# A change to a kernel

A Trainium2 kernel in Tile. Each change is traced through the code before it is run; then its result is given, and at the end why.

## The inputs

From the reference program:

~~~python
D_MODEL = 1024
BATCH = 1
SEQ = 256
DEPTH = 1
POOL_WINDOWS = (2, 4, 8, 16)
POOL_GROUPS = len(POOL_WINDOWS)
POOL_WIDTH = D_MODEL // 2
POOL_GROUP_DIM = POOL_WIDTH // POOL_GROUPS
ATTN_HEADS = 8
HEAD_DIM = 64
ATTN_WIDTH = ATTN_HEADS * HEAD_DIM
MOBA_BLOCK = 256
MOBA_TOPK = 3
MOBA_Q_CHUNK = 64
ROPE_THETA = 500000.0
ROT_DIM = HEAD_DIM // 4
N_BRANCHES = 2
IN_PROJ_WIDTH = POOL_WIDTH + 3 * ATTN_WIDTH + N_BRANCHES * D_MODEL
PEER_HEADS = 8
PEER_NKEYS = 128
PEER_EXPERTS = PEER_NKEYS * PEER_NKEYS
PEER_QDIM = 256
PEER_HALF = PEER_QDIM // 2
PEER_TOPK = 16
PEER_TOKEN_CHUNK = 128
EPS = 1e-6
NEG = -1e30
CHUNK = 64
N_HEADS_A = 8
N_HEADS_B = 8
D_A = N_HEADS_A * HEAD_DIM
D_B = N_HEADS_B * HEAD_DIM
D_MIX = D_A + D_B
N_LEFT_CHUNKS = 8
BAND_CHUNKS = N_LEFT_CHUNKS + 1
REL_CLIP = 128
Q_BLOCK = 128
D_FF = 2816
CONV_WIDTH = 3
LN_EPS = 1e-5
DEEPNORM_ALPHA = (2.0 * DEPTH) ** 0.25
DEEPNORM_BETA = (8.0 * DEPTH) ** -0.25
PROJ_COLS = 3 * D_A + N_HEADS_A + 3 * D_B
def setup_inputs(seed=0):
    out = dict(first_inputs(seed))
    for name, value in second_inputs(seed + 1).items():
        if name != "x":
            out[name + "_2"] = value
    return out
def setup_inputs(seed=0):
    import zlib
    import numpy as np
    out = dict(_drawn_inputs(seed))
    spreads = {}
    factors = {'b_ada': 4.549,
     'norm_mix_g': 8.0,
     'pool_scale': 3.049,
     'norm_ffn_g': 18.483,
     'norm_final_g': 2.731,
     'b_forget_2': 37.784,
     'rel_bias_2': 3.541,
     'ln1_b_2': 2.828,
     'conv_b_2': 6.493,
     'ln2_b_2': 2.839}
    for name, (base, spread) in spreads.items():
        noise = np.random.default_rng([zlib.crc32(name.encode()), seed]).standard_normal(out[name].shape)
        drawn = base * np.exp(spread * noise) if base else spread * noise
        out[name] = __import__('jax').numpy.asarray(drawn.astype(out[name].dtype))
    for name, factor in factors.items():
        out[name] = (out[name] * factor).astype(out[name].dtype)
    return out
~~~

## The kernel

This version passes the check below. Parts that the changes do not touch are left out, as marked.

~~~python
from contextlib import ExitStack
import concourse.bass as bass
import concourse.tile as tile
from concourse import mybir
from concourse._compat import with_exitstack
F32 = mybir.dt.float32
F32R = mybir.dt.float32r
I32 = mybir.dt.int32
U32 = mybir.dt.uint32
AF = mybir.ActivationFunctionType
OP = mybir.AluOpType
AX = mybir.AxisListType
T, D = 256, 1024
KC = D // 128
NKEY = 128
NH, K = 8, 16
BIG = 1e30
EPS = 1e-6
LN_EPS = 1e-5
ALPHA = 2.0 ** 0.25
D_FF = 2816
FC = D_FF // 128
class Weights:
    def __init__(self, nc, pool, blocks, raw_ahead, split_ahead):
        self.nc, self.pool, self.blocks = nc, pool, blocks
        self.raw_ahead, self.split_ahead = raw_ahead, split_ahead
        self.raw, self.parts, self.ring, self.n_raw, self.n_split = {}, {}, set(), 0, 0
        self.limit, self.queue = len(blocks), nc.sync
    def _tile(self, i, tag, dt, bufs):
        a, b = self.blocks[i][1]
        t = self.pool.tile([128, 1056], dt, tag=tag, name=tag, bufs=bufs)
        return t[:, :a * b].rearrange("p (a b) -> p a b", a=a)
    def _split(self, i):
        raw = self.raw[i]
        if not self.blocks[i][2]:
            self.parts[i] = raw
            return
        hi = self._tile(i, "hi", F32R, self.split_ahead)
        lo = self._tile(i, "lo", F32R, self.split_ahead)
        self.nc.scalar.copy(hi, raw)
        self.nc.vector.tensor_tensor(lo, raw, hi.bitcast(F32), op=OP.subtract)
        self.parts[i] = (hi, lo)
        self.ring.discard(i)
    def place(self, i, t):
        a, b = self.blocks[i][1]
        self.raw[i] = t[:, :a * b].rearrange("p (a b) -> p a b", a=a)
        self.queue.dma_start(self.raw[i], self.blocks[i][0])
    def prefetch(self, upto=None):
        upto = min(len(self.blocks) if upto is None else upto, self.limit)
        while self.n_raw < upto and (self.n_raw in self.raw or len(self.ring) < self.raw_ahead):
            i = self.n_raw
            if i not in self.raw:
                self.raw[i] = self._tile(i, "raw", F32, self.raw_ahead)
                self.queue.dma_start(self.raw[i], self.blocks[i][0])
                self.ring.add(i)
            self.n_raw += 1
    def ensure(self, first, upto):
        self.ring = {i for i in self.ring if i >= first}
        self.prefetch()
        while self.n_split < min(upto, self.n_raw):
            self._split(self.n_split)
            self.n_split += 1
            self.prefetch()
    def get(self, i, ahead=None):
        self.ensure(i, i + (ahead or self.split_ahead))
        return self.parts.pop(i)
class Steps:
    def __init__(self, *gens):
        self.gens = list(gens)
    def run(self, n=1):
        for _ in range(n):
            while self.gens:
                try:
                    next(self.gens[0])
                    break
                except StopIteration:
                    self.gens.pop(0)
    def drain(self):
        while self.gens:
            self.run()
@with_exitstack
def fused_blocks_kernel(ctx: ExitStack, tc: tile.TileContext, a, out: bass.AP):
    nc = tc.nc
    ctx.enter_context(tc.manual_schedule())
    const = ctx.enter_context(tc.tile_pool(name="const", bufs=1))
    big = ctx.enter_context(tc.tile_pool(name="big", bufs=1))
    wpool = ctx.enter_context(tc.tile_pool(name="wpool", bufs=1))
    ps = ctx.enter_context(tc.tile_pool(name="ps", bufs=1, space=bass.MemoryType.PSUM))
    def slot(tag, name, dt=F32):
        return big.tile([128, 2048], dt, tag=tag, name=name)
    def slot3(tag, name, a_, dt=F32):
        return slot(tag, name, dt).rearrange("p (a b) -> p a b", a=a_)
    mm_pool = []
    def open_mm():
        mm_es = ExitStack()
        mm_pool[:] = [mm_es, mm_es.enter_context(tc.tile_pool(name="mm", bufs=2, space=bass.MemoryType.PSUM))]
    def close_mm():
        mm_pool[0].close()
    def mm_tile():
        return mm_pool[1].tile([128, 512], F32, tag="mm", name="mm")
    def aux_tile(name="aux"):
        return ps.tile([128, 512], F32, tag="aux", name=name, bufs=2)
    def mm3(o, lh, ll, rh, rl, first, last):
        nc.tensor.matmul(o, lh, rh, start=first, stop=False)
        nc.tensor.matmul(o, lh, rl, start=False, stop=False)
        nc.tensor.matmul(o, ll, rh, start=False, stop=last)
    def split(hi, lo, src):
        nc.scalar.copy(hi, src)
        nc.vector.tensor_tensor(lo, src, hi.bitcast(F32), op=OP.subtract)
    blocks, W = [], {}
    def block(src, shape, do_split=True):
        blocks.append((src, shape, do_split))
        return len(blocks) - 1
    def cols(key, w, c0, n):
        src = w[:, c0:c0 + n].rearrange("(k p) f -> p k f", p=128)
        W[key] = [block(src[:, k:k + 4], (4, n)) for k in range(0, w.shape[0] // 128, 4)]
    def add_dot(n):
        W["dot", n] = block(a["w_ada_t"][n * 128:(n + 1) * 128].rearrange("p (o f) -> p o f", o=1), (1, 1024), False)
    def add_ada(g, kc, half):
        c0 = g * 2048 + half * 1024
        W["ada", g, kc, half] = block(a["w_ada"][0][kc * 128:(kc + 1) * 128, c0:c0 + 1024]
                                      .rearrange("p (o f) -> p o f", o=2), (2, 512), False)
    def in_block(j, g):
        src = a["w_in"][0][g * 512:(g + 1) * 512, j * 256:(j + 1) * 256].rearrange("(k p) f -> p k f", p=128)
        W.setdefault(("in", j), []).append(block(src, (4, 256)))
    FIRST = (2, 3, 4, 5)
    for g in range(2):
        for kc in range(4 * g, 4 * g + 4):
            add_dot(8 + kc)
            add_dot(kc)
        for j in FIRST:
            in_block(j, g)
    later = [(g, kc, half) for g in (1, 2) for kc in range(KC) for half in range(2)]
    for j in (6, 7, 0, 1, 8, 9, 10, 11, 12, 13, 14, 15):
        for g in range(2):
            in_block(j, g)
            add_ada(*later.pop(0))
    for j in range(4):
        for key, name in (("bp", "w_branch_pool"), ("ba", "w_branch_attn")):
            cols((key, j), a[name][0], j * 256, 256)
            add_ada(*later.pop(0))
    for j in range(4):
        cols(("out", j), a["w_out"][0], j * 256, 256)
    for j in range(8):
        cols(("wq", j), a["peer_wq"][0], j * 256, 256)
    in2_order = [1544, 2056, 2568, 1800, 2312, 2824, 256, 768, 1280, 0, 512, 1024]
    for c0 in in2_order:
        cols(("in2", c0), a["w_in_2"][0], c0, 264 if c0 == 1280 else 256)
    w_out2 = a["w_out_2"][0].rearrange("(k p) f -> p k f", p=128)
    for g in (1, 0):
        for j in range(4):
            W["out2", g, j] = block(w_out2[:, 4 * g:4 * g + 4, j * 256:(j + 1) * 256], (4, 256))
    w_up, w_down = a["w_up_2"][0], a["w_down_2"][0]
    for j in range(FC // 2 + 1):
        if j < FC // 2:
            cols(("up", j, 0), w_up, j * 256, 256)
            cols(("up", j, 1), w_up, D_FF + j * 256, 256)
        if j > 0:
            for kc in (2 * j - 2, 2 * j - 1):
                W["down", kc] = block(w_down[kc * 128:(kc + 1) * 128].rearrange("p (o f) -> p o f", o=1), (1, 1024))
    ws = Weights(nc, wpool, blocks, 7, 4)
    wq_blocks = [i for j in range(8) for i in W["wq", j]]
    def place(tag, first):
        t = slot3(tag, "wq" + tag, 2)
        for n in range(2):
            ws.place(wq_blocks[first + n], t[:, n])
    side, ada_side = [Steps()], [Steps()]
    def ends(outs, i, kc, n):
        return kc == 0 and i == 0, kc == n - 1 and i == len(outs) - 1
    def token_major(key, acts, outs, steps=(1, 1), shared=True):
        n = len(W[key]) * 4
        for g, i in enumerate(W[key]):
            w = ws.get(i)
            for t, o in enumerate(outs):
                ts = slice(t * 128, (t + 1) * 128)
                for k in range(4):
                    kc = 4 * g + k
                    h, l = acts(kc)
                    mm3(o, h[:, ts], l[:, ts], w[0][:, k, :], w[1][:, k, :], *(ends(outs, t, kc, n) if shared else (kc == 0, kc == n - 1)))
            ada_side[0].run()
            side[0].run(steps[g])
    def feature_major(key, acts, outs, steps=(1, 1)):
        n = len(W[key]) * 4
        for g, i in enumerate(W[key]):
            w = ws.get(i)
            for f, o in enumerate(outs):
                fs = slice(f * 128, (f + 1) * 128)
                for k in range(4):
                    kc = 4 * g + k
                    h, l = acts(kc)
                    mm3(o, w[0][:, k, fs], w[1][:, k, fs], h, l, *ends(outs, f, kc, n))
            ada_side[0].run()
            side[0].run(steps[g])
    def parts(hi, lo):
        return lambda kc: (hi[:, kc, :], lo[:, kc, :])
    def halves(o):
        return [o[:, 0:256], o[:, 256:512]]
    def pair3(o):
        return o.rearrange("p (c t) -> p c t", c=2)
    c_col = const.tile([128, 2, KC], F32, name="c_col")
    nc.sync.dma_start(c_col[:, 0], a["c_t"])
    ada_buf = slot3("A", "ada_buf", 2)
    c_all, ada_out = ada_buf[:, 0], ada_buf[:, 1]
    nc.sync.dma_start(c_all, a["c"].to_broadcast([128, D]))
    xT = slot3("B", "xT", KC)
    nc.sync.dma_start(xT, a["x_t"])
    vcol = const.tile([128, 76], F32, name="vcol")
    nc.sync.dma_start(vcol, a["cols1"])
    ws.prefetch(6)
    ident = const.tile([128, 128], F32, name="ident")
    nc.scalar.dma_start(ident, a["ident"])
    es = ExitStack()
    tmp = es.enter_context(tc.tile_pool(name="tmp1", bufs=2))
    pp = es.enter_context(tc.tile_pool(name="pp1", bufs=1, space=bass.MemoryType.PSUM))
    open_mm()
    ones = const.tile([128, 128], F32, name="ones")
    nc.vector.memset(ones, 1.0)
    eps_t = const.tile([128, 2], F32, name="eps_t")
# ... lines 219 to 223 left out
    G_MIX, P_SCALE, G_FFN, G_FIN = 48, 56, 60, 68
    modc = const.tile([128, 48], F32, name="modc")
    def square_sums(o, sq, dcs):
        for dc in dcs:
            for t in range(2):
                nc.tensor.matmul(o[:, t:t + 1], sq[:, dc, t * 128:(t + 1) * 128], ones[:, 0:1],
                                 start=dc == 0 and t == 0, stop=dc == KC - 1 and t == 1)
    def rstd_rows(o, rstd):
        nc.scalar.activation(rstd, o[:, 0:2], AF.Sqrt, bias=eps_t[:, 0:1], scale=1.0 / D)
        nc.vector.reciprocal(rstd, rstd)
        rows = o[:, 128:384]
        for t in range(2):
            nc.tensor.matmul(rows[:, t * 128:(t + 1) * 128], rstd[:, t:t + 1].to_broadcast([128, 128]), ident,
                             start=t == 0, stop=t == 1)
        return rows
    def softmax(tmp, neg):
        mn = tmp.tile([128, 2], F32, tag="mn", name="mn")
        sm = tmp.tile([128, 2], F32, tag="sm", name="sm")
        p = tmp.tile([128, 384], F32, tag="p", name="p", bufs=3)
        cs = (slice(0, 128), slice(128, 384))
        for i, s in enumerate(cs):
            nc.vector.tensor_reduce(mn[:, i:i + 1], neg[:, s], axis=AX.X, op=OP.min)
        for i, s in enumerate(cs):
            nc.scalar.activation(p[:, s], neg[:, s], AF.Exp, bias=mn[:, i:i + 1], scale=-1.0,
                                 accum_out=sm[:, i:i + 1])
        nc.vector.reciprocal(sm, sm)
        for i, s in enumerate(cs):
            nc.vector.tensor_scalar(p[:, s], p[:, s], sm[:, i:i + 1], None, op0=OP.mult)
        return p
    def attention(pp, tmp, qT, kT, v, logits, y_hi, y_lo, heads=range(8)):
        p, pts, yp = {}, {}, {}
        for i in range(8 + 3):
            if 0 <= i - 2 < 8:
                h = heads[i - 2]
                pt = pp.tile([128, 384], F32, tag="s", name="pt", bufs=2)
                for n in range(3):
                    nc.tensor.transpose(pt[:, n * 128:(n + 1) * 128], p[h][:, n * 128:(n + 1) * 128], ident)
                pts[h] = tmp.tile([128, 384], F32, tag="pts", name="pts")
                nc.scalar.copy(pts[h], pt)
            if 0 <= i - 3 < 8:
                h = heads[i - 3]
                c, b = h // 2, 64 * (h % 2)
                if b == 0:
                    yp[c] = pp.tile([128, 256], F32, tag="y", name="yp", bufs=1)
                vs, tp = slice(h * 64, (h + 1) * 64), (0, b)
                nc.tensor.matmul(yp[c][b:b + 64, 0:256], v[:, 0, vs], pts[h][:, 0:256], start=True, stop=False,
                                 tile_position=tp)
# ... lines 271 to 274 left out
            if i < 8:
                h = heads[i]
                c, b = h // 2, 64 * (h % 2)
                sc = pp.tile([128, 384], F32, tag="s", name="sc", bufs=2)
# ... lines 279 to 284 left out
                neg = tmp.tile([128, 384], F32, tag="neg", name="neg")
                logits.finish(h, neg, sc)
                p[h] = softmax(tmp, neg)
            yield
    sq = slot3("E", "sq", KC)
    rstd = const.tile([128, 2], F32, name="rstd")
    nc.scalar.activation(sq, xT, AF.Square)
    xn = slot3("F", "xn", KC)
    def mod_dot(n):
        w = ws.get(W["dot", n], 1)
        nc.vector.scalar_tensor_tensor(ada_out, w[:, 0], 1.0, c_all, op0=OP.mult, op1=OP.mult, accum_out=modc[:, n:n + 1])
    mod_row = {}
    def modulation():
        for g in (1, 2):
            mp = pp.tile([128, 512], F32, tag="o", name="mp")
            for kc in range(KC):
                for half in range(2):
                    w = ws.get(W["ada", g, kc, half])
                    for n in range(2):
                        j = 2 * half + n
                        nc.tensor.matmul(mp[32 * j:32 * j + 32, :], c_rep[:, kc, :], w[:, n, :],
                                         start=kc == 0, stop=kc == KC - 1, tile_position=(0, 32 * j))
                    if (kc, half) == (KC - 1, 1):
                        mod_row[g] = tmp.tile([128, 512], F32, tag="modrow", name="modrow", bufs=1)
                        nc.vector.tensor_copy(mod_row[g], mp)
                    if (g, kc, half) == (2, 1, 0):
                        mod_columns(1)
                    yield
    def mod_columns(g):
        mt = aux_tile("mt")
        for b in range(4):
            nc.tensor.transpose(mt[:, b * 128:(b + 1) * 128], mod_row[g][:, b * 128:(b + 1) * 128], ident)
        v = mt.rearrange("p (b j r) -> p j b r", b=4, j=4)[:, :, :, 0]
        s = slice(16 * g, 16 * g + 16)
        nc.vector.tensor_tensor(modc[:, s].rearrange("p (j b) -> p j b", j=4), v,
                                vcol[:, s].rearrange("p (j b) -> p j b", j=4), op=OP.add)
    A1 = const.tile([128, KC], F32, name="A1")
    def subtract(lo, full, hi):
        nc.vector.tensor_tensor(lo, full, hi.bitcast(F32), op=OP.subtract)
    def affine_split(his, los, fulls, srcs, scales, biases, between=None):
        last = None
        for hi, lo, f, src, scale, bias in zip(his, los, fulls, srcs, scales, biases):
            nc.scalar.activation(hi, src, AF.Identity, bias=bias, scale=scale)
            nc.vector.tensor_scalar(f, src, scale, bias, op0=OP.mult, op1=OP.add)
            if last:
                subtract(*last)
            last = (lo, f, hi)
            if between:
                next(between, None)
        subtract(*last)
    def blocks_of(t):
        return [t[:, kc, :] for kc in range(KC)]
    def columns(t, c0=0):
        return [t[:, c0 + kc:c0 + kc + 1] for kc in range(KC)]
    hh, hl = slot3("C", "hh", KC, F32R), slot3("D", "hl", KC, F32R)
    full = (tmp.tile([128, 256], F32, tag="mtmp", name="mtmp", bufs=3) for _ in range(KC))
    qk = slot3("G", "qk", 8)
    qT, kT = qk[:, 0:4, :], qk[:, 4:8, :]
    uv = slot3("H", "uv", 4)
    utok, vtok = uv[:, 0:2, :], uv[:, 2:4, :]
    h_parts = parts(hh, hl)
    qk_ps = [mm_tile(), mm_tile()] + [pp.tile([128, 512], F32, tag=tag, name="qk_ps") for tag in ("o", "y")]
    raws = {}
    def rope(j):
        rp = aux_tile("rp")
        nc.tensor.matmul(rp, rot, raws[j], start=True, stop=True)
        t = tmp.tile([128, 2, 256], F32, tag="rtmp", name="rtmp")
        nc.vector.tensor_tensor(t, pair3(rp), cs[:, 1:2, :].to_broadcast([128, 2, 256]), op=OP.mult)
        dst = qk[:, 2 * (j - 2):2 * (j - 2) + 2, :]
        nc.vector.tensor_tensor(dst, pair3(raws[j]), cs[:, 0:1, :].to_broadcast([128, 2, 256]), op=OP.mult)
        nc.vector.tensor_tensor(dst, dst, t, op=OP.add)
    for g in range(2):
        ks = slice(4 * g, 4 * g + 4)
        for kc in range(4 * g, 4 * g + 4):
            mod_dot(8 + kc)
            mod_dot(kc)
            if kc == 2:
                sq_ps = aux_tile()
                square_sums(sq_ps, sq, range(KC))
                rs = rstd_rows(sq_ps, rstd)
            if kc in (3, 4):
                nc.vector.tensor_tensor(xn[:, ks], xT[:, ks], rs[:, None, :].to_broadcast([128, 4, 256]), op=OP.mult)
        for c0 in (4 * g, 8 + 4 * g):
            nc.vector.tensor_tensor(modc[:, c0:c0 + 4], modc[:, c0:c0 + 4], vcol[:, c0:c0 + 4], op=OP.add)
        nc.vector.scalar_tensor_tensor(A1[:, ks], modc[:, 8 + 4 * g:12 + 4 * g], 1.0,
                                       vcol[:, G_MIX + 4 * g:G_MIX + 4 * g + 4], op0=OP.add, op1=OP.mult)
        affine_split(blocks_of(hh)[ks], blocks_of(hl)[ks], full, blocks_of(xn)[ks], columns(A1)[ks], columns(modc)[ks],
                     (ws.ensure(W["in", FIRST[0]][g], W["in", FIRST[0]][g] + n) for n in (0, 1, 1, 2)))
        if g == 0:
            rot = tmp.tile([128, 128], F32, name="rot", bufs=1)
            nc.scalar.dma_start(rot, a["rot"])
            cs = tmp.tile([128, 2, 256], F32, name="cs", bufs=1)
            nc.scalar.dma_start(cs, a["rope"])
        for j, o in zip(FIRST, qk_ps):
            w = ws.get(W["in", j][g])
            for f, of in enumerate(halves(o)):
                fs = slice(f * 128, (f + 1) * 128)
                for k in range(4):
                    kc = 4 * g + k
                    mm3(of, w[0][:, k, fs], w[1][:, k, fs], *h_parts(kc), *ends(halves(o), f, kc, KC))
            if g == 1:
                if j > FIRST[0]:
                    rope(j - 1)
                raws[j] = tmp.tile([128, 512], F32, tag="qraw", name="qraw")
                nc.scalar.activation(raws[j], o, AF.Copy, scale=-0.125 if j < 4 else 1.0)
    rope(FIRST[-1])
    cmask = const.tile([128, 384], F32, name="cmask")
    nc.sync.dma_start(cmask, a["cmask"])
    band = slot("K", "band")[:, :1536].rearrange("p (g f) -> p g f", g=4)
    nc.sync.dma_start(band, a["band"])
    pw = tmp.tile([128, 4, 128], F32, name="pw", bufs=1)
    nc.sync.dma_start(pw, a["pool_w"][0].rearrange("g i o -> i g o"))
    keyT = slot3("L", "keyT", 16)
    nc.sync.dma_start(keyT, a["keys_t"])
    nc.vector.tensor_tensor(c_col[:, 0], c_col[:, 0], c_col[:, 1], op=OP.mult)
    c_rep = const.tile([128, KC, 32], F32, name="c_rep")
    nc.vector.tensor_copy(c_rep, c_col[:, 0, :, None].to_broadcast([128, KC, 32]))
    ada_side[0] = Steps(modulation())
    def token_block(j, dst):
        o = mm_tile()
        token_major(("in", j), h_parts, halves(o))
        c0 = (j % 2) * 256
        nc.scalar.copy(dst[:, :, c0:c0 + 256], pair3(o))
    token_block(6, vtok)
    token_block(7, vtok)
    class CausalLogits:
        add = None
        @staticmethod
        def finish(h, neg, sc):
            nc.vector.tensor_tensor(neg, sc, cmask, op=OP.add)
    def two_parts(tag, name):
        t = slot3(tag, name, 8, F32R)
        return t[:, 0:4, :], t[:, 4:8, :]
    yh, yl = two_parts("I", "y_moba")
    poh, pol = two_parts("J", "y_pool")
    def pool_steps():
        df = {}
        for i in range(5):
            if i > 0:
                g = i - 1
                o = aux_tile("pl2")
                nc.tensor.matmul(o[:, :256], pw[:, g, :], df[g], start=True, stop=True)
                m = tmp.tile([128, 256], F32, tag="pm", name="pm")
                nc.scalar.activation(m, o[:, :256], AF.Copy, scale=vcol[:, P_SCALE + g:P_SCALE + g + 1])
                split(poh[:, g, :], pol[:, g, :], m)
            if i < 4:
                gs = slice(i * 128, (i + 1) * 128)
                o = aux_tile("pl")
                nc.tensor.matmul(o[:, 0:256], utok[:, 0, gs], band[:, i, 0:256], start=True, stop=False)
                nc.tensor.matmul(o[:, 128:256], utok[:, 1, gs], band[:, i, 256:384], start=False, stop=True)
                df[i] = tmp.tile([128, 256], F32, tag="df", name="df")
                nc.scalar.copy(df[i], o[:, :256])
            yield
    side[0] = Steps(attention(pp, tmp, qT, kT, vtok, CausalLogits, yh, yl), pool_steps())
    token_block(0, utok)
    token_block(1, utok)
    gate = [slot3("E", "gate_p", KC), slot3("F", "gate_a", KC)]
    for j in range(8, 16):
        o = mm_tile()
        feature_major(("in", j), h_parts, halves(o))
        fc, b = (2 * (j - 8)) % 8, (j - 8) // 4
        if j == 11:
            nc.scalar.activation(gate[0][:, 0:6], gate[0][:, 0:6], AF.Sigmoid)
        nc.scalar.activation(gate[b][:, fc:fc + 2, :], pair3(o), AF.Copy if j < 11 else AF.Sigmoid)
    side[0].drain()
    warm = const.tile([128, 1], F32, name="warm")
    nc.scalar.activation(warm, eps_t[:, 0:1], AF.Sqrt)
    place("G", 2)
    place("K", 11)
    mh, ml = slot3("C", "mh", KC, F32R), slot3("D", "ml", KC, F32R)
    for j in range(4):
        m = []
        for n, (key, y) in enumerate((("bp", parts(poh, pol)), ("ba", parts(yh, yl)))):
            o = mm_tile()
            feature_major((key, j), y, halves(o))
            t = tmp.tile([128, 2, 256], F32, tag=f"m{n}", name=f"m{n}")
            nc.vector.tensor_tensor(t, pair3(o), gate[n][:, 2 * j:2 * j + 2], op=OP.mult)
            m.append(t)
        nc.vector.tensor_tensor(m[0], m[0], m[1], op=OP.add)
        split(mh[:, 2 * j:2 * j + 2, :], ml[:, 2 * j:2 * j + 2, :], m[0])
    mod_columns(2)
    A2 = const.tile([128, KC], F32, name="A2")
    nc.vector.scalar_tensor_tensor(A2, modc[:, 32:40], 1.0, vcol[:, G_FFN:G_FFN + 8], op0=OP.add, op1=OP.mult)
    place("J", 4)
    sq2 = slot3("E", "sq2", KC)
    xa = slot3("A", "xa", KC)
    sq_ps = pp.tile([128, 512], F32, tag="y", name="sq_ps2")
    for j in range(4):
        o = mm_tile()
        feature_major(("out", j), parts(mh, ml), halves(o))
        if j:
            square_sums(sq_ps, sq2, (2 * j - 2, 2 * j - 1))
        for f in range(2):
            dc = 2 * j + f
            nc.vector.scalar_tensor_tensor(xT[:, dc, :], o[:, f * 256:(f + 1) * 256], modc[:, 16 + dc:17 + dc],
                                           xT[:, dc, :], op0=OP.mult, op1=OP.add)
            nc.scalar.activation(sq2[:, dc, :], xT[:, dc, :], AF.Square)
            nc.scalar.activation(xa[:, dc, :], xT[:, dc, :], AF.Copy, scale=A2[:, dc:dc + 1])
    square_sums(sq_ps, sq2, (6, 7))
    rs = rstd_rows(sq_ps, rstd)
    h2h, h2l = slot3("C", "h2h", KC, F32R), slot3("D", "h2l", KC, F32R)
    h2T = slot3("F", "h2T", KC)
    rs_sb = tmp.tile([128, 256], F32, name="rs_sb", bufs=1)
    nc.scalar.copy(rs_sb, rs)
    shift2 = columns(modc, 24)
    def h2_rest(kc):
        nc.vector.scalar_tensor_tensor(h2l[:, kc, :], xa[:, kc, :], shift2[kc], h2h[:, kc, :].bitcast(F32),
                                       op0=OP.add, op1=OP.subtract)
    for kc in (2, 4, 6):
        nc.gpsimd.tensor_tensor(xa[:, kc, :], xa[:, kc, :], rs_sb, op=OP.mult)
    for kc in range(KC):
        if kc not in (2, 4, 6):
            nc.vector.tensor_tensor(xa[:, kc, :], xa[:, kc, :], rs, op=OP.mult)
        nc.scalar.activation(h2h[:, kc, :], xa[:, kc, :], AF.Identity, bias=shift2[kc])
        if kc:
            h2_rest(kc - 1)
    h2_rest(KC - 1)
    close_mm()
    es.close()
    es = ExitStack()
    pp = es.enter_context(tc.tile_pool(name="pp2", bufs=1, space=bass.MemoryType.PSUM))
    open_mm()
    kp = es.enter_context(tc.tile_pool(name="kp", bufs=2))
    iota16 = const.tile([128, 16], F32, name="iota16")
    nc.gpsimd.iota(iota16, pattern=[[1, 16]], base=0, channel_multiplier=0, allow_small_or_imprecise_dtypes=True)
    scores, experts, gsm = {}, {}, {}
    def queries(h):
        o = mm_tile()
        for g, i in enumerate(W["wq", h]):
            w = ws.get(i, 2 if h == 0 else None)
            for f in range(2):
                fs = slice(f * 128, (f + 1) * 128)
                for k in range(4):
                    kc = 4 * g + k
                    mm3(o[:, f * 256:(f + 1) * 256], w[0][:, k, fs], w[1][:, k, fs], h2h[:, kc, :], h2l[:, kc, :],
                        kc == 0 and f == 0, kc == KC - 1 and f == 1)
            if g == 0:
                yield
        qv = kp.tile([128, 512], F32, tag="qv", name="qv")
        nc.scalar.copy(qv, o)
        yield
        sp = aux_tile("sp")
        for t in range(2):
            for f in range(2):
                nc.tensor.matmul(sp[:, (2 * t + f) * 128:(2 * t + f + 1) * 128],
                                 qv[:, f * 256 + t * 128:f * 256 + t * 128 + 128], keyT[:, 2 * h + f, :],
                                 start=True, stop=True)
        scores[h] = kp.tile([128, 4, 128], F32, tag="scores", name="scores", bufs=8)
        nc.scalar.copy(scores[h], sp.rearrange("p (a b) -> p a b", a=4))
        yield
    def top16(vals, idx, src, scratch):
        nc.vector.max(vals[:, 0:8], src)
        nc.vector.max_index(idx[:, 0:8], vals[:, 0:8], src)
        yield
        nc.vector.match_replace(scratch, vals[:, 0:8], src, -3e38)
        nc.vector.max(vals[:, 8:16], scratch)
        nc.vector.max_index(idx[:, 8:16], vals[:, 8:16], scratch)
        yield
    def topk(t, h):
        s = scores[h][:, 2 * t:2 * t + 2]
        sv = kp.tile([128, 2, K], F32, tag="sv", name="sv")
        si = kp.tile([128, 2, K], U32, tag="si", name="si")
        cv = kp.tile([128, K], F32, tag="cv", name="cv")
        ci = kp.tile([128, K], U32, tag="ci", name="ci")
        scr = kp.tile([128, 256], F32, tag="scr", name="scr", bufs=1)
        for i in range(2):
            yield from top16(sv[:, i], si[:, i], s[:, i], scr[:, :128])
        cand = kp.tile([128, K, K], F32, tag="cand", name="cand", bufs=1)
        nc.vector.tensor_tensor(cand, sv[:, 0, :, None].to_broadcast([128, K, K]),
                                sv[:, 1, None, :].to_broadcast([128, K, K]), op=OP.add)
        flat = cand.rearrange("p a b -> p (a b)")
        sif = kp.tile([128, 2, K], F32, tag="sif", name="sif")
        nc.vector.tensor_copy(sif, si)
        rc = kp.tile([128, 2, K], U32, tag="rc", name="rc")
        rcf = kp.tile([128, 2, K], F32, tag="rcf", name="rcf")
        sel = kp.tile([128, 2, K], F32, tag="sel", name="sel")
        ex = kp.tile([128, K], I32, tag="ex", name="ex", bufs=3)
        experts[t, h] = ex
        def select(k0, n):
            ks = slice(k0, k0 + n)
            nc.vector.tensor_single_scalar(rc[:, 0, ks], ci[:, ks], 4, op=OP.logical_shift_right)
            nc.vector.tensor_single_scalar(rc[:, 1, ks], ci[:, ks], 15, op=OP.bitwise_and)
            nc.vector.tensor_copy(rcf[:, :, ks], rc[:, :, ks])
            yield
            for f in range(2):
                eq = kp.tile([128, K, K], F32, tag="eq", name="eq", bufs=1)
                e = eq[:, 0:n]
                nc.vector.tensor_tensor(e, rcf[:, f, ks, None].to_broadcast([128, n, K]),
                                        iota16[:, None, :].to_broadcast([128, n, K]), op=OP.is_equal)
                nc.vector.tensor_tensor(e, e, sif[:, f, None, :].to_broadcast([128, n, K]), op=OP.mult)
                nc.vector.tensor_reduce(sel[:, f, ks], e, axis=AX.X, op=OP.add)
                yield
            nc.vector.scalar_tensor_tensor(ex[:, ks], sel[:, 0, ks], float(NKEY), sel[:, 1, ks], op0=OP.mult, op1=OP.add)
        best = top16(cv, ci, flat, scr)
        if (t, h) == (0, 0):
            next(best)
            yield from select(0, 8)
            yield
            yield from best
            yield from select(8, 8)
        else:
            yield from best
            yield from select(0, 16)
        ng = kp.tile([128, 1], F32, tag="ng", name="ng")
        nc.vector.tensor_single_scalar(ng, cv[:, 0:1], -1.0, op=OP.mult)
        g = kp.tile([128, K], F32, tag="g", name="g", bufs=3)
        sm = kp.tile([128, 1], F32, tag="gs", name="gs")
        nc.scalar.activation(g, cv, AF.Exp, bias=ng, accum_out=sm)
        nc.vector.reciprocal(sm, sm)
        nc.vector.tensor_scalar(g, g, sm, None, op0=OP.mult)
        gsm[t, h] = g
        yield
    def token_rows(o, src, t, c0, n):
        for i in range(n):
            nc.tensor.transpose(o[:, i * 128:(i + 1) * 128], src[:, c0 + i, t * 128:(t + 1) * 128], ident)
    tags = {"u": ["E", "H", "I"], "v": ["A", "G", "J"]}
    tables = {"u": a["peer_u"][0], "v": a["peer_v"][0]}
    counts, rows = {"u": 0, "v": 0}, {}
    def gather(kind, unit, k):
        if k % 2 == 0:
            rows[kind] = slot3(tags[kind][counts[kind] % 3], kind + "rows", 2)
            counts[kind] += 1
        g = rows[kind][:, k % 2, :]
        nc.gpsimd.indirect_dma_start(out=g, out_offset=None, in_=tables[kind],
                                     in_offset=bass.IndirectOffsetOnAxis(ap=experts[unit][:, k:k + 1], axis=0))
        return g
    st = const.tile([128, 4], F32, name="st")
    def finish_tile(t, acc):
        y = slot3("F", "y_peer", 2)
        for n in range(2):
            s = slice(n * 512, (n + 1) * 512)
            x1 = aux_tile()
            token_rows(x1, xT, t, 4 * n, 4)
            nc.vector.tensor_tensor(y[:, 0, s], acc[:, s], gate2[:, s], op=OP.mult)
            nc.vector.tensor_tensor(y[:, 1, s], y[:, 0, s], x1, op=OP.add)
            nc.scalar.activation(y[:, 0, s], y[:, 1, s], AF.Square, accum_out=st[:, n:n + 1])
        nc.vector.tensor_tensor(st[:, 2:3], st[:, 0:1], st[:, 1:2], op=OP.add)
        nc.scalar.activation(st[:, 3:4], st[:, 2:3], AF.Sqrt, bias=eps_t[:, 0:1], scale=1.0 / D)
        nc.vector.reciprocal(st[:, 3:4], st[:, 3:4])
        for n in range(2):
            s = slice(n * 512, (n + 1) * 512)
            nc.vector.scalar_tensor_tensor(xin[:, t, s], y[:, 1, s], st[:, 3:4], gfin[:, s], op0=OP.mult, op1=OP.mult)
        for n in range(2):
# ... lines 628 to 633 left out
    first_in2 = W["in2", in2_order[0]][0]
    ws.limit = first_in2 + 2
    Steps(queries(0)).drain()
    for kc in range(KC):
        nc.scalar.activation(h2T[:, kc, :], xa[:, kc, :], AF.Identity, bias=shift2[kc])
    h2rows = pp.tile([128, 1024], F32, tag="h2", name="h2rows")
# ... lines 640 to 642 left out
    dot = kp.tile([128, 1024], F32, tag="dot", name="dot", bufs=1)
    more_queries = Steps(*(queries(h) for h in range(1, NH)))
    units = [(t, h) for t in range(2) for h in range(NH)]
    HK = K // 2
# ... lines 647 to 649 left out
    for n, run in enumerate(runs + [None]):
        prev = runs[n - 1] if n else None
        if run:
            unit, half = run
            after = units[n // 2 + 1] if n // 2 + 1 < len(units) else None
            if half == 0:
                act = kp.tile([128, K], F32, tag="act", name="act")
                if after and n:
                    next_topk = Steps(topk(*after))
            if n == 14:
                close_mm()
                pp_rows = es.enter_context(tc.tile_pool(name="pp_rows", bufs=1, space=bass.MemoryType.PSUM))
                h2rows_1 = pp_rows.tile([128, 1024], F32, name="h2rows_1")
# ... lines 663 to 676 left out
        if prev and prev[0][1] == 0 and prev[1] == 0:
            acc = pp.tile([128, 1024], F32, tag="acc", name="acc")
        for k in range(HK):
# ... lines 680 to 689 left out
            if prev:
                dg = kp.tile([128, 128], F32, tag="dg", name="dg", bufs=3)
                nc.scalar.activation(dg, ident, AF.Copy, scale=wgts[prev][:, k:k + 1])
                for c in range(2):
                    s = slice(c * 512, (c + 1) * 512)
                    nc.tensor.matmul(acc[:, s], dg, v[:, s], start=prev == ((prev[0][0], 0), 0) and k == 0,
                                     stop=prev == ((prev[0][0], NH - 1), 1) and k == HK - 1)
        if not run:
            ws.limit, ws.queue = len(blocks), nc.gpsimd
            ws.prefetch()
            ws.queue = nc.sync
        if run:
            if half == 1:
                next_topk.drain()
            w = kp.tile([128, HK], F32, tag="wgt", name="wgt")
            ks = slice(half * HK, (half + 1) * HK)
            nc.scalar.activation(w, act[:, ks], AF.Gelu)
            nc.vector.tensor_tensor(w, w, gsm[unit][:, ks], op=OP.mult)
# ... lines 708 to 716 left out
    pp = es.enter_context(tc.tile_pool(name="pp3", bufs=1, space=bass.MemoryType.PSUM))
    open_mm()
    fp = es.enter_context(tc.tile_pool(name="fp", bufs=2))
    def to_features(src, hi, lo, scale, bias):
        tiles = [mm_tile(), aux_tile(), mm_tile(), aux_tile()]
        for kc in range(KC):
            for t in range(2):
                nc.tensor.transpose(tiles[kc // 2][:, (kc % 2) * 256 + t * 128:(kc % 2) * 256 + (t + 1) * 128],
                                    src[:, t, kc * 128:(kc + 1) * 128], ident)
        full = (fp.tile([128, 256], F32, tag="feat", name="feat", bufs=3) for _ in range(KC))
        affine_split(blocks_of(hi), blocks_of(lo), full, [o for t in tiles for o in halves(t)], columns(scale),
                     columns(bias))
    biases = [slot(tag, "bias")[:, :1536].rearrange("p (h s) -> p h s", h=4) for tag in "AF"]
    for i in range(2):
        nc.sync.dma_start(biases[i], a["bias"][:, 4 * i:4 * i + 4])
    tri = fp.tile([128, 128], F32, name="tri", bufs=1)
    nc.sync.dma_start(tri, a["tri"])
    bfg = fp.tile([128, 8], F32, name="bfg", bufs=1)
    nc.sync.dma_start(bfg, a["b_forget_2"].to_broadcast([128, 8]))
    col2 = const.tile([128, 192], F32, name="col2")
# ... lines 737 to 745 left out
    ftok = fp.tile([128, 2, 8], F32, name="ftok", bufs=1)
    lf = fp.tile([128, 2, 8], F32, name="lf", bufs=1)
    ncum = fp.tile([128, 2, 8], F32, name="ncum", bufs=1)
    x_parts = parts(xh, xl)
    def features2(c0, dst, scale, steps=(0, 0)):
        o = mm_tile()
        feature_major(("in2", c0), x_parts, halves(o), steps)
        nc.scalar.activation(dst, pair3(o), AF.Copy, scale=scale)
    def tokens2(c0, dst, steps=(0, 0)):
        o = mm_tile()
        token_major(("in2", c0), x_parts, halves(o), steps)
        nc.scalar.copy(dst, pair3(o))
    class FoxLogits:
        @staticmethod
        def add(h, o, i):
            l0 = lf[:, 0, h:h + 1].to_broadcast([128, 128])
            if i == 0:
                nc.tensor.matmul(o, l0, tri, start=False, stop=True)
            else:
                l1 = lf[:, 1, h:h + 1].to_broadcast([128, 128])
                nc.tensor.matmul(o[:, 0:128], l0, tri, start=False, stop=False)
                nc.tensor.matmul(o[:, 128:256], l0, ones, start=False, stop=False)
                nc.tensor.matmul(o[:, 128:256], l1, tri, start=False, stop=True)
        @staticmethod
        def finish(h, neg, sc):
            for i, s in enumerate((slice(0, 128), slice(128, 384))):
                nc.vector.scalar_tensor_tensor(neg[:, s], sc[:, s], ncum[:, i, h:h + 1], cmask[:, s],
                                               op0=OP.add, op1=OP.add)
# ... lines 774 to 776 left out
        def finish(h, neg, sc):
            nc.vector.tensor_tensor(neg, sc, biases[h // 4][:, h % 4], op=OP.subtract)
            nc.vector.memset(neg[0:64, 64:128], BIG)
            nc.vector.memset(neg[0:64, 320:384], BIG)
# ... lines 781 to 794 left out
    sp_ = fp.tile([128, 2, 8], F32, name="sp_", bufs=1)
# ... lines 796 to 802 left out
    def cum_steps():
        o = aux_tile()
        nc.tensor.matmul(o[:, 0:8], tri, lf[:, 0], start=True, stop=True)
        nc.tensor.matmul(o[:, 8:16], ones, lf[:, 0], start=True, stop=False)
        nc.tensor.matmul(o[:, 8:16], tri, lf[:, 1], start=False, stop=True)
        nc.scalar.activation(ncum, o[:, 0:16].rearrange("p (t h) -> p t h", t=2), AF.Copy, scale=-1.0)
        yield
    side[0] = Steps(cum_steps(), attention(pp, fp, qka[:, 0:4], qka[:, 4:8], va, FoxLogits, yah, yal,
                                           heads=(4, 5, 6, 7, 0, 1, 2, 3)))
# ... lines 812 to 815 left out
    def out2(g, j, y, order=(0, 1, 2, 3)):
        w = ws.get(W["out2", g, j])
        for t in range(2):
            ts = slice(t * 128, (t + 1) * 128)
            for k in order:
                h, l = y(k)
                mm3(mixed[j][:, t * 256:(t + 1) * 256], h[:, ts], l[:, ts], w[0][:, k, :], w[1][:, k, :],
                    g == 1 and k == order[0] and t == 0, g == 0 and k == order[-1] and t == 1)
# ... lines 824 to 831 left out
    def row_stats(fp, bs):
        mv = fp.tile([128, 4], F32, tag="mv", name="mv")
        nc.vector.bn_aggr(mv[:, 0:2], bs.rearrange("p a b -> p (a b)"))
        nc.scalar.activation(mv[:, 2:3], mv[:, 1:2], AF.Sqrt, bias=eps_t[:, 1:2])
        nc.vector.reciprocal(mv[:, 2:3], mv[:, 2:3])
        nc.vector.scalar_tensor_tensor(mv[:, 3:4], mv[:, 0:1], -1.0, mv[:, 2:3], op0=OP.mult, op1=OP.mult)
        return mv
    def gain_bias(x, gb):
        nc.vector.tensor_tensor(x, x, gb[:, 0], op=OP.mult)
        nc.vector.tensor_tensor(x, x, gb[:, 1], op=OP.add)
    r1 = slot3("E", "r1", 2)
    bs = fp.tile([128, 2, 4, 6], F32, name="bs", bufs=1)
    nc.scalar.activation(warm, eps_t[:, 0:1], AF.Sqrt)
    for j in range(4):
        out2(0, j, parts(yah, yal), (2, 3, 0, 1))
        s = slice(j * 256, (j + 1) * 256)
        for t in range(2):
            nc.vector.scalar_tensor_tensor(r1[:, t, s], xin[:, t, s], ALPHA, mixed[j][:, t * 256:(t + 1) * 256],
# ... lines 850 to 862 left out
    pp = es.enter_context(tc.tile_pool(name="pp4", bufs=1, space=bass.MemoryType.PSUM))
    open_mm()
    fp = es.enter_context(tc.tile_pool(name="fp4", bufs=2))
    down = [pp.tile([128, 1024], F32, tag=f"down{t}", name=f"down{t}") for t in range(2)]
    def conv(o, c, tag):
        u = fp.tile([128, 2, 256], F32, tag=tag, name=tag)
        for f in range(2):
            src, dst = o[:, f * 256:(f + 1) * 256], u[:, f, :]
            nc.scalar.activation(dst, src, AF.Identity, bias=ccol[:, 3, c + f:c + f + 1],
                                 scale=ccol[:, 2, c + f:c + f + 1])
            for n in (1, 2):
                nc.vector.scalar_tensor_tensor(dst[:, n:], src[:, :256 - n], ccol[:, 2 - n, c + f:c + f + 1],
                                               dst[:, n:], op0=OP.mult, op1=OP.add)
        return u
    x2_parts = parts(xh2, xl2)
    y = {}
    def down_proj(kc, w, tiles=(0, 1)):
        yh_, yl_ = y[kc // 2]
        for t in tiles:
            ts = slice((kc % 2) * 256 + t * 128, (kc % 2) * 256 + (t + 1) * 128)
            for n in range(2):
                ns = slice(n * 512, (n + 1) * 512)
                mm3(down[t][:, ns], yh_[:, ts], yl_[:, ts], w[0][:, 0, ns], w[1][:, 0, ns], kc == 0, kc == FC - 1)
    for j in range(FC // 2 + 1):
# ... lines 887 to 892 left out
        if j > 0:
            if j < FC // 2:
                for kc in (2 * j - 2, 2 * j - 1):
                    down_proj(kc, ws.get(W["down", kc]))
            else:
                w = [ws.get(W["down", kc]) for kc in (2 * j - 2, 2 * j - 1)]
                for t in range(2):
                    for i in range(2):
                        down_proj(2 * j - 2 + i, w[i], (t,))
        if j < FC // 2:
            nc.scalar.activation(us[1], us[1], AF.Gelu_apprx_tanh)
            nc.vector.tensor_tensor(us[0], us[0], us[1], op=OP.mult)
            y[j] = [fp.tile([128, 512], F32R, tag=n, name=n) for n in ("yh", "yl")]
# ... lines 906 to 908 left out
    bs = fp.tile([128, 2, 2, 6], F32, name="bs", bufs=1)
    nc.scalar.activation(warm, eps_t[:, 0:1], AF.Sqrt)
    for t in range(2):
        for n in range(2):
            s = slice(n * 512, (n + 1) * 512)
            nc.vector.scalar_tensor_tensor(r2[:, t, s], xm[:, t, s], ALPHA, down[t][:, s], op0=OP.mult, op1=OP.add)
            nc.vector.bn_stats(bs[:, t, n], r2[:, t, s])
        mv = row_stats(fp, bs[:, t])
        for n in range(2):
            s = slice(n * 512, (n + 1) * 512)
            nc.vector.scalar_tensor_tensor(r2[:, t, s], r2[:, t, s], mv[:, 0:1], lnp[1][:, 0, s],
                                           op0=OP.subtract, op1=OP.mult)
# ... lines 921 to 925 left out
_NAMES = ["c", "w_ada", "w_in", "pool_w", "w_branch_pool", "w_branch_attn", "w_out", "peer_wq", "peer_u", "peer_v", "w_in_2", "b_forget_2", "w_out_2", "ln1_g_2", "ln1_b_2", "w_up_2",
          "w_down_2", "ln2_g_2", "ln2_b_2"]
def _constants(np):
    c = {"ident": np.eye(128, dtype=np.float32)}
    rot = np.zeros((128, 128), np.float32)
    for b in (0, 64):
        for i in range(8):
            rot[b + 8 + i, b + i] = -1.0
            rot[b + i, b + 8 + i] = 1.0
    c["rot"] = rot
    half = 8
    inv = np.float32(500000.0) ** (-np.arange(half, dtype=np.float32) / np.float32(half))
# ... lines 938 to 948 left out
    c["tri"] = (q <= k).astype(np.float32)
    band = np.zeros((128, 4, 384), np.float32)
    for g, w in enumerate((2, 4, 8, 16)):
        full = np.zeros((T, T), np.float32)
        for t in range(T):
            lo = max(t + 1 - w, 0)
            full[lo:t + 1, t] = np.float32(1.0) / np.float32(min(t + 1, w))
            full[t, t] -= np.float32(1.0)
        band[:, g, 0:256] = full[0:128]
        band[:, g, 256:384] = full[128:256, 128:256]
    c["band"] = band
    return c
def kernel(**inputs):
    import numpy as np
    import concourse.bacc as _bacc
    import concourse.tile as _tile
    from concourse import mybir as _mybir
    from concourse.bass_utils import run_bass_kernel_spmd as _run
    arrays = {n: np.ascontiguousarray(inputs[n]) for n in _NAMES}
    arrays["cols1"] = np.ascontiguousarray(np.concatenate([np.ravel(inputs[n]) for n in (
# ... lines 969 to 982 left out
    aps = {n: nc.dram_tensor(f"in_{n}_dram", v.shape, _mybir.dt.from_np(v.dtype), kind="ExternalInput").ap()
           for n, v in arrays.items()}
    o = nc.dram_tensor("out_0_dram", (1, T, D), _mybir.dt.from_np(np.dtype("float32")), kind="ExternalOutput").ap()
# ... lines 986 to 990 left out
~~~

## The check

Each version is built for the chip and then run in the instruction-level simulator with its race detector on. The run must end, and the outputs must be finite and agree with the reference within bounds. A version can fail by a data race, a semaphore race, a deadlock, NaN or inf, wrong values, a read of memory that it has not written, or a refusal by the build. The simulator fills memory that was never written with NaN and refuses most reads of bytes that still belong to an earlier tile. Tile gives a tile its slot at its first write; tiles of one tag take their slots in the order in which the code first writes them, while other ready work may be reordered; a deadlock over slots is found when the kernel is built.

## Change 1, to the kernel above

~~~diff
--- before.py
+++ after.py
@@ -158,7 +158,7 @@
         if j > 0:
             for kc in (2 * j - 2, 2 * j - 1):
                 W["down", kc] = block(w_down[kc * 128:(kc + 1) * 128].rearrange("p (o f) -> p o f", o=1), (1, 1024))
-    ws = Weights(nc, wpool, blocks, 7, 4)
+    ws = Weights(nc, wpool, blocks, 7, 6)
     wq_blocks = [i for j in range(8) for i in W["wq", j]]
     def place(tag, first):
         t = slot3(tag, "wq" + tag, 2)
@@ -371,9 +371,9 @@
         affine_split(blocks_of(hh)[ks], blocks_of(hl)[ks], full, blocks_of(xn)[ks], columns(A1)[ks], columns(modc)[ks],
                      (ws.ensure(W["in", FIRST[0]][g], W["in", FIRST[0]][g] + n) for n in (0, 1, 1, 2)))
         if g == 0:
-            rot = tmp.tile([128, 128], F32, name="rot", bufs=1)
+            rope_c = slot("J", "rope_c")
+            rot, cs = rope_c[:, 0:128], rope_c[:, 512:1024].rearrange("p (a b) -> p a b", a=2)
             nc.scalar.dma_start(rot, a["rot"])
-            cs = tmp.tile([128, 2, 256], F32, name="cs", bufs=1)
             nc.scalar.dma_start(cs, a["rope"])
         for j, o in zip(FIRST, qk_ps):
             w = ws.get(W["in", j][g])
@@ -385,14 +385,14 @@
             if g == 1:
                 if j > FIRST[0]:
                     rope(j - 1)
-                raws[j] = tmp.tile([128, 512], F32, tag="qraw", name="qraw")
+                raws[j] = tmp.tile([128, 2, 256], F32, tag="qraw", name="qraw").rearrange("p a b -> p (a b)")
                 nc.scalar.activation(raws[j], o, AF.Copy, scale=-0.125 if j < 4 else 1.0)
     rope(FIRST[-1])
     cmask = const.tile([128, 384], F32, name="cmask")
     nc.sync.dma_start(cmask, a["cmask"])
-    band = slot("K", "band")[:, :1536].rearrange("p (g f) -> p g f", g=4)
+    pool_c = slot("K", "pool_c")
+    band, pw = (pool_c[:, c].rearrange("p (g f) -> p g f", g=4) for c in (slice(0, 1536), slice(1536, 2048)))
     nc.sync.dma_start(band, a["band"])
-    pw = tmp.tile([128, 4, 128], F32, name="pw", bufs=1)
     nc.sync.dma_start(pw, a["pool_w"][0].rearrange("g i o -> i g o"))
     keyT = slot3("L", "keyT", 16)
     nc.sync.dma_start(keyT, a["keys_t"])
@@ -457,7 +457,7 @@
         for n, (key, y) in enumerate((("bp", parts(poh, pol)), ("ba", parts(yh, yl)))):
             o = mm_tile()
             feature_major((key, j), y, halves(o))
-            t = tmp.tile([128, 2, 256], F32, tag=f"m{n}", name=f"m{n}")
+            t = tmp.tile([128, 2, 256], F32, tag=("rtmp", "qraw")[n], name=f"m{n}")
             nc.vector.tensor_tensor(t, pair3(o), gate[n][:, 2 * j:2 * j + 2], op=OP.mult)
             m.append(t)
         nc.vector.tensor_tensor(m[0], m[0], m[1], op=OP.add)
@@ -484,7 +484,7 @@
     rs = rstd_rows(sq_ps, rstd)
     h2h, h2l = slot3("C", "h2h", KC, F32R), slot3("D", "h2l", KC, F32R)
     h2T = slot3("F", "h2T", KC)
-    rs_sb = tmp.tile([128, 256], F32, name="rs_sb", bufs=1)
+    rs_sb = tmp.tile([128, 256], F32, tag="mtmp", name="rs_sb", bufs=3)
     nc.scalar.copy(rs_sb, rs)
     shift2 = columns(modc, 24)
     def h2_rest(kc):
@@ -520,7 +520,7 @@
                         kc == 0 and f == 0, kc == KC - 1 and f == 1)
             if g == 0:
                 yield
-        qv = kp.tile([128, 512], F32, tag="qv", name="qv")
+        qv = kp.tile([128, 512], F32, tag="qv", name="qv", bufs=1)
         nc.scalar.copy(qv, o)
         yield
         sp = aux_tile("sp")
@@ -567,8 +567,8 @@
             nc.vector.tensor_copy(rcf[:, :, ks], rc[:, :, ks])
             yield
             for f in range(2):
-                eq = kp.tile([128, K, K], F32, tag="eq", name="eq", bufs=1)
-                e = eq[:, 0:n]
+                eq = kp.tile([128, 256], F32, tag="scr", name="eq", bufs=1)
+                e = eq.rearrange("p (a b) -> p a b", a=K)[:, 0:n]
                 nc.vector.tensor_tensor(e, rcf[:, f, ks, None].to_broadcast([128, n, K]),
                                         iota16[:, None, :].to_broadcast([128, n, K]), op=OP.is_equal)
                 nc.vector.tensor_tensor(e, e, sif[:, f, None, :].to_broadcast([128, n, K]), op=OP.mult)
~~~

### Trace

1. The hunks in order.
 - `Weights(..., 7, 6)`: `wpool` tags `hi` and `lo` go from 4 to 6 buffers of 4224 bytes, and the default look-ahead in `get` becomes 6.
 - `rot`, `cs` move from `tmp` into `big` tag J, columns 0:128 and 512:1024.
 - `raws[j]` becomes a `[128, 2, 256]` tile, flattened, tag `qraw`.
 - `band`, `pw` share one K tile, columns 0:1536 and 1536:2048.
 - `m0`, `m1` take tags `rtmp`, `qraw`; `rs_sb` takes `mtmp`.
 - `qv` drops to 1 buffer.
 - `eq` moves from its own tag to tag `scr`, bufs=1.
 No PSUM tile and no engine of an instruction changes.

2. Space with `tmp` open.
 - `big`, tags A to L: 12 * 8192 = 98304.
 - `wpool`: (7 + 6 + 6) * 4224 = 80256.
 - `tmp`: mtmp 3072, rtmp 4096, qraw 4096, p 4608, pts 3072, neg 3072, modrow 2048, df 2048, pm 2048, mn and sm 128, which is 28288.
 - Printed `const` tiles: c_col 64, vcol 320, ident 512, ones 512, eps_t 32, modc 192, rstd 32, A1 32, cmask 1536, c_rep 1024, warm 32, A2 32, iota16 64, st 32, col2 768, which is 5184.
 The sum is 212032 against about 212,800, so about 800 bytes remain. Lines 219 to 223 are left out, so the total is not complete, but the printed part fits.

3. Space with `kp` open: qv 2048, scores 16384, sv and si 512, cv and ci 256, scr 1024, cand 1024, sif, rc, rcf and sel 1024, ex 192, ng 64, g 192, gs 64, act 128, dot 4096, dg 1536, wgt 64. That is 28608, and the whole is 212352, leaving about 500 bytes. Some `kp` lines are left out. Printed tiles fit here too; refusal for space stays a secondary risk.

4. Look-ahead 6: can a split need a `hi` slot whose reader is not yet emitted? `get(i)` splits through i+5. The blocks i to i+5 fill six slots and i-1 has had its matmuls emitted. The final pair `w = [ws.get(...) for kc in ...]` holds two blocks at once, but nothing follows them in `blocks`, so no third claim arises. No cycle here.

5. Does the longer look-ahead reach a block before `place` supplies it? Let L be the last ada block. The out blocks are L+1 to L+8, and the wq blocks start at L+9. `get(L)` splits L+1 to L+5. The ring keeps L and takes L+6 to L+10; wq2 and wq3 (L+11, L+12) are already placed and take no ring place; L+13, which is wq4, then gets a raw tile as seventh. `place("J", 4)` later replaces `self.raw[wq4]` with the J view and loads the same data. Its split has not happened, since splits stop at L+5. The result is one wasted DMA, with the right bytes read. `place("G", 2)` and `place("K", 11)` come long before prefetch gets there.

6. J for the rope constants: who else owns J at that time? `two_parts("J", "y_pool")` is first written by `split(poh...)` in `pool_steps`, after `rope(FIRST[-1])` emitted the last read of `rot` and `cs`. Both DMAs fill exactly the columns read: 128 for `rot`, 2 * 256 for `cs`. Columns 128:512 are never read. The next owner's first write can wait on accesses all emitted earlier.

7. K: `pw` is 4 * 128 = 512 columns from 1536 to 2048, disjoint from `band`. Reads of both end in `pool_steps`, and `side[0].drain()` precedes `place("K", 11)`. The generator yields two views for two names. This one closes.

8. `raws[j]`: for j=4 the slot of `raws[2]` is wanted; `rope(2)` was emitted at j=3. For j=5 the same holds with `rope(3)` at j=4. The flattened view is contiguous, so matmul and `pair3` see the same elements. `m0` and `m1` begin after the last rope, one per tag per trip with two buffers; trip 2 reuses trip 0's slots, whose last reads, in `split` for `m0` and in the add before it for `m1`, were emitted. `rs_sb` is the same size as the `mtmp` tiles, all of whose reads lie behind.

9. `qv` with one buffer: the four `sp` matmuls of head h are emitted before the generator of head h+1 starts, because `Steps` runs them one after another. The ScalarE copy for h+1 waits only on earlier TensorE work.

10. `eq` on tag `scr`, ordinary unit: `yield from best` finishes first, so the last accesses of `scr` (`match_replace`, `max`, `max_index` on `scratch`) stand before the first `eq` write. Then eq f=0, released by its `tensor_reduce`, then eq f=1. The slot passes in program order. The next unit's `scr` starts after that. At full n=16 the view has 256 elements, which fits.

11. Unit (0, 0) takes the other branch: `next(best)`, `yield from select(0, 8)`, `yield`, `yield from best`, `yield from select(8, 8)`. Emission on VectorE:
 a. Four halves of `top16` on `sv`; `match_replace(scratch, ...)` writes `scr`, which takes the single slot.
 b. `next(best)`: `max` and `max_index` on `flat`, no scratch.
 c. `select(0, 8)`: eq f=0, first written by the `is_equal` `tensor_tensor`. It needs the single `scr` slot.
 d. The rest of `best`: `nc.vector.match_replace(scratch, vals[:, 0:8], src, -3e38)` with `scratch` = the old `scr` tile, then `max` and `max_index` reading it.
 Is the old tile finished at c? No: three accesses of it come in d. Its release depends on all its accessors, so the slot is free only after d.

12. Can d run before c? Both are on nc.vector, and the Trainium skill states VectorE's queue is strict FIFO. The order is fixed at build. The kernel enters `tc.manual_schedule()`, which points to keeping the written order. Then the `is_equal` write waits for a release that needs `match_replace` behind it on the same engine: a cycle. By data alone d does not need `select(0, 8)`: it reads `flat` and `cv[:, 0:8]` and writes columns 8:16. A scheduler free to lift d over c would escape. That freedom is the only way out. With the old own tag for `eq` no such claim existed.

13. Weighing: the J and K sharing, the tag reuse in `tmp`, the single `qv` and the deeper look-ahead all close. Space is tight but the printed sum fits. The first fault expected is the slot cycle on `scr` in unit (0, 0), found when the kernel is built. A data race or stale read is less likely, since Tile withholds the slot rather than sharing it. The forecast is a deadlock.

Verdict before the run: it deadlocks (chance of passing: 14 in 100).

### Result

The version deadlocked.

~~~text
DeadlockException: Deadlock detected!
Tile raw_2433 (needed by I-2434, InstDMACopy from kernel.py::54) is waiting for a slot of tag 'raw' (without tag= or offset=, a tile's tag is its name) of pool 'wpool' (bufs=7); all of that tag's slots are held by raw_1976, raw_1982, raw_2012, raw_2049, raw_2079, raw_2120, raw_2217.
Tile eq_2408 (needed by I-2409, InstTensorTensor from kernel.py::572) is waiting for a slot of tag 'scr' of pool 'kp' (bufs=1); all of that tag's slots are held by scr_2384.
If the tiles on a line above must be live at the same time, raise bufs= for their tag or give some of them another tag.
  line 986, in kernel: with _tile.TileContext(nc) as tc:
~~~

## Trying a fix

Steps 11 and 12 found it: `scr_2384` holds the one `scr` slot while `eq_2408`, for the `is_equal` write `I-2409`, waits. The `raw` line, with `raw_2433` against seven holders, is likely a consequence: their splits' subtractions queue on the same VectorE. Scratch needs a fresh tile per use.

~~~diff
--- before.py
+++ after.py
@@ -533,8 +533,9 @@
         nc.scalar.copy(scores[h], sp.rearrange("p (a b) -> p a b", a=4))
         yield
-    def top16(vals, idx, src, scratch):
+    def top16(vals, idx, src, width):
         nc.vector.max(vals[:, 0:8], src)
         nc.vector.max_index(idx[:, 0:8], vals[:, 0:8], src)
         yield
+        scratch = kp.tile([128, 256], F32, tag="scr", name="scr", bufs=1)[:, :width]
         nc.vector.match_replace(scratch, vals[:, 0:8], src, -3e38)
         nc.vector.max(vals[:, 8:16], scratch)
@@ -547,7 +548,6 @@
         cv = kp.tile([128, K], F32, tag="cv", name="cv")
         ci = kp.tile([128, K], U32, tag="ci", name="ci")
-        scr = kp.tile([128, 256], F32, tag="scr", name="scr", bufs=1)
         for i in range(2):
-            yield from top16(sv[:, i], si[:, i], s[:, i], scr[:, :128])
+            yield from top16(sv[:, i], si[:, i], s[:, i], 128)
         cand = kp.tile([128, K, K], F32, tag="cand", name="cand", bufs=1)
         nc.vector.tensor_tensor(cand, sv[:, 0, :, None].to_broadcast([128, K, K]),
@@ -576,5 +576,5 @@
                 yield
             nc.vector.scalar_tensor_tensor(ex[:, ks], sel[:, 0, ks], float(NKEY), sel[:, 1, ks], op0=OP.mult, op1=OP.add)
-        best = top16(cv, ci, flat, scr)
+        best = top16(cv, ci, flat, 256)
         if (t, h) == (0, 0):
             next(best)
~~~

Each scratch tile now begins at its `match_replace` and ends at the following `max_index`, with no `yield` between. Each `eq` likewise ends at its `tensor_reduce`, so the single slot passes in written order in both branches. The pool gains no byte, where a separate `eq` tag would exceed the trace's spare bytes, about 500. Left-out callers of `top16` and a look-ahead fault hidden by the deadlock remain the risks, both judged small. Chance of passing: 85 in 100.

The patched version passed the check.

The run confirms that the slot cycle is gone and that no other fault stops the check; the patched version was not run on a chip. The patch cures the fault for the check and gives up no part of the change: `eq` stays on tag `scr` with `bufs=1`. That the `raw` line was a consequence fits the pass, though no run isolated it. The printed lines show no other place to mend.

## Why change 1 failed

The rule is Tile's: a tile's slot is released only after all the accesses of that tile, and the next tile of the tag takes it at its first write. Before the change, `tag="eq"` gave the comparison tile a slot of its own, so `select(0, 8)` could run between the two halves of `best` while the scratch tile still had accesses to come.

On a chip. The build stops while the instructions are being ordered, so no program exists and nothing reaches a chip.

The trace in hindsight. The forecast was right. Steps 11 and 12 decided it, and they hold. Steps 2 and 3 rested on left-out lines for a complete space total. Step 12's doubt, whether the scheduler might lift the rest of `best` over `select(0, 8)`, is settled: it did not. The patched version keeps the look-ahead of 6, the shared J and K tiles, the reused `tmp` tags, the single `qv` and `eq` on tag `scr`, so the conclusions of steps 4 to 10 agree with the check, though no run tested one of those hunks alone. By the printed tiles its `kp` total stays as step 3 counts it. The trace did not foresee the `raw` line of the message, a likely consequence.

To carry over. When two tiles are merged under one tag with `bufs=1`, follow every generator branch that interleaves their uses. If a use of the old tile is ordered after the new one's first write, by the written order that `tc.manual_schedule()` keeps on the same engine or by a chain of waits through other engines, the slot can never be released. With more buffers the same holds once tiles with such uses still to come hold every slot of the tag.
